# PSUM bank pools regrouped: the two single-bank tags folded into three-deep projection and score tags, with every user moved over

A Trainium2 kernel in Tile, reviewed for correctness before it was run.

## The reference

~~~python
import jax, jax.numpy as jnp
from jax import lax
import numpy as np
D_MODEL = 1024
BATCH = 1
SEQ = 512
DEPTH = 2
CHUNK = 64
EPS = 1e-6
A_HEADS = 4
A_WIDTH = D_MODEL
A_HEAD_DIM = A_WIDTH // A_HEADS
CONV_WIDTH = 4
B_HEADS = 8
B_WIDTH = D_MODEL
B_HEAD_DIM = B_WIDTH // B_HEADS
SB_BLOCK = 128
POOL_WINDOWS = (2, 4, 8, 16)
C_GROUPS = len(POOL_WINDOWS)
C_WIDTH = 2 * D_MODEL
C_GROUP_DIM = C_WIDTH // C_GROUPS
N_EVEN = (DEPTH + 1) // 2
N_ODD = DEPTH // 2
EVEN_SPLITS = [A_WIDTH] * 5 + [A_HEADS] * 2 + [B_WIDTH] * 4
EVEN_IN = sum(EVEN_SPLITS)
EVEN_OUT = A_WIDTH + B_WIDTH
ODD_IN = 2 * C_WIDTH
kernel_name = "hybrid_mlstm_stickbreak_pool_trunk"
def rmsnorm(x, g):
    xf = x.astype(jnp.float32)
    y = xf * lax.rsqrt(jnp.mean(xf * xf, axis=-1, keepdims=True) + EPS)
    return y * g.astype(jnp.float32)
def causal_dwconv(x, w):
    K = w.shape[0]
    S = x.shape[1]
    xp = jnp.pad(x, ((0, 0), (K - 1, 0), (0, 0)))
    return sum(xp[:, k:k + S] * w[k].astype(jnp.float32) for k in range(K))
def split_cols(u, sizes):
    idx = list(np.cumsum(sizes)[:-1])
    return jnp.split(u, idx, axis=-1)
def mlstm(q, k, v, ig, lf):
    Bn, S, H, dh = q.shape
    nc = S // CHUNK
    k = k * (dh ** -0.5)
    def chunks4(t):
        return t.reshape(Bn, nc, CHUNK, H, dh).transpose(1, 0, 3, 2, 4)
    def chunks3(t):
        return t.reshape(Bn, nc, CHUNK, H).transpose(1, 0, 3, 2)
    xs = (chunks4(q), chunks4(k), chunks4(v), chunks3(ig), chunks3(lf))
    tri = jnp.tril(jnp.ones((CHUNK, CHUNK), dtype=bool))
    def step(carry, inp):
        C, n, m = carry
        qc, kc, vc, ic, fc = inp
        b = jnp.cumsum(fc, axis=-1)
        Dm = jnp.where(tri, b[..., :, None] - b[..., None, :] + ic[..., None, :], -1e30)
        m_inter = b + m[..., None]
        m_t = jnp.maximum(m_inter, jnp.max(Dm, axis=-1))
        W = jnp.exp(Dm - m_t[..., None])
        Sc = jnp.einsum('bhtd,bhsd->bhts', qc, kc) * W
        s_inter = jnp.exp(m_inter - m_t)
        num = (jnp.einsum('bhts,bhsd->bhtd', Sc, vc)
               + s_inter[..., None] * jnp.einsum('bhvk,bhtk->bhtv', C, qc))
        den = jnp.sum(Sc, axis=-1) + s_inter * jnp.einsum('bhk,bhtk->bht', n, qc)
        h = num / jnp.maximum(jnp.abs(den), jnp.exp(-m_t))[..., None]
        g = b[..., -1]
        a = g[..., None] - b + ic
        m_new = jnp.maximum(g + m, jnp.max(a, axis=-1))
        decay = jnp.exp(g + m - m_new)
        wa = jnp.exp(a - m_new[..., None])
        C_new = decay[..., None, None] * C + jnp.einsum('bhs,bhsv,bhsk->bhvk', wa, vc, kc)
        n_new = decay[..., None] * n + jnp.einsum('bhs,bhsk->bhk', wa, kc)
        return (C_new, n_new, m_new), h
    init = (jnp.zeros((Bn, H, dh, dh), jnp.float32),
            jnp.zeros((Bn, H, dh), jnp.float32),
            jnp.zeros((Bn, H), jnp.float32))
    _, hs = lax.scan(step, init, xs)
    return hs.transpose(1, 0, 3, 2, 4).reshape(Bn, S, H * dh)
def stick_breaking(q, k, v):
    S, dh = q.shape[2], q.shape[3]
    scale = dh ** -0.5
    outs = []
    for blk in range(S // SB_BLOCK):
        q0 = blk * SB_BLOCK
        q1 = q0 + SB_BLOCK
        z = jnp.einsum('bhqd,bhkd->bhqk', q[:, :, q0:q1], k[:, :, :q1]) * scale
        mask = jnp.arange(q1)[None, :] < (q0 + jnp.arange(SB_BLOCK))[:, None]
        log_1mb = jnp.where(mask, jax.nn.log_sigmoid(-z), 0.0)
        after = lax.cumsum(log_1mb, axis=3, reverse=True) - log_1mb
        A = jnp.where(mask, jnp.exp(jax.nn.log_sigmoid(z) + after), 0.0)
        outs.append(jnp.einsum('bhqk,bhkd->bhqd', A, v[:, :, :q1]))
    return jnp.concatenate(outs, axis=2)
def multiscale_pool(p):
    S = p.shape[1]
    cs = jnp.cumsum(p, axis=1)
    cs0 = jnp.pad(cs, ((0, 0), (1, 0), (0, 0), (0, 0)))
    t = jnp.arange(S)
    outs = []
    for g, w in enumerate(POOL_WINDOWS):
        upper = cs0[:, 1:, g]
        lower = jnp.pad(cs0[:, :S + 1 - w, g], ((0, 0), (w - 1, 0), (0, 0)))
        cnt = jnp.minimum(t + 1, w).astype(jnp.float32)
        outs.append((upper - lower) / cnt[None, :, None] - p[:, :, g])
    return jnp.stack(outs, axis=2)
def head_norm(h, g, n_heads):
    Bn, S, W = h.shape
    hh = h.reshape(Bn, S, n_heads, W // n_heads)
    hh = hh * lax.rsqrt(jnp.mean(hh * hh, axis=-1, keepdims=True) + EPS)
    return hh.reshape(Bn, S, W) * g.astype(jnp.float32)
def even_layer(x, pre_g, post_g, w_in, conv_w, b_i, b_f, hn_g, w_out):
    Bn, S, _ = x.shape
    h = rmsnorm(x, pre_g)
    u = h @ w_in.astype(jnp.float32)
    qa, ka, va, oa, za, ia, fa, qb, kb, vb, zb = split_cols(u, EVEN_SPLITS)
    qk = jax.nn.silu(causal_dwconv(jnp.concatenate([qa, ka], axis=-1), conv_w))
    qa, ka = qk[..., :A_WIDTH], qk[..., A_WIDTH:]
    ig = ia + b_i.astype(jnp.float32)
    lf = jax.nn.log_sigmoid(fa + b_f.astype(jnp.float32))
    hs = (Bn, S, A_HEADS, A_HEAD_DIM)
    ha = mlstm(qa.reshape(hs), ka.reshape(hs), va.reshape(hs), ig, lf)
    ha = jax.nn.sigmoid(oa) * ha
    ya = head_norm(ha, hn_g, A_HEADS) * jax.nn.silu(za)
    def heads(t):
        return t.reshape(Bn, S, B_HEADS, B_HEAD_DIM).transpose(0, 2, 1, 3)
    hb = stick_breaking(heads(qb), heads(kb), heads(vb))
    hb = hb.transpose(0, 2, 1, 3).reshape(Bn, S, B_WIDTH)
    yb = hb * jax.nn.silu(zb)
    y = jnp.concatenate([ya, yb], axis=-1) @ w_out.astype(jnp.float32)
    return x + rmsnorm(y, post_g).astype(x.dtype)
def odd_layer(x, pre_g, post_g, w_in, pool_w, pool_scale, w_out):
    Bn, S, _ = x.shape
    h = rmsnorm(x, pre_g)
    u = h @ w_in.astype(jnp.float32)
    p, z = u[..., :C_WIDTH], u[..., C_WIDTH:]
    pooled = multiscale_pool(p.reshape(Bn, S, C_GROUPS, C_GROUP_DIM))
    mixed = jnp.einsum('bsgc,gce->bsge', pooled, pool_w.astype(jnp.float32))
    mixed = mixed.reshape(Bn, S, C_WIDTH) * pool_scale.astype(jnp.float32)
    y = (mixed * jax.nn.silu(z)) @ w_out.astype(jnp.float32)
    return x + rmsnorm(y, post_g).astype(x.dtype)
def setup_inputs(seed: int = 0) -> dict:
    key = jax.random.key(seed)
    ks = jax.random.split(key, 14)
    f32 = jnp.float32
    x = jax.random.normal(ks[0], (BATCH, SEQ, D_MODEL), f32)
    pre_norm_g = 1.0 + 0.02 * jax.random.normal(ks[1], (DEPTH, D_MODEL), f32)
    post_norm_g = 1.0 + 0.02 * jax.random.normal(ks[2], (DEPTH, D_MODEL), f32)
    w_in_ab = jax.random.normal(ks[3], (N_EVEN, D_MODEL, EVEN_IN), f32) * D_MODEL ** -0.5
    conv_qk = jax.random.normal(ks[4], (N_EVEN, CONV_WIDTH, 2 * A_WIDTH), f32) * CONV_WIDTH ** -0.5
    bias_i = 0.1 * jax.random.normal(ks[5], (N_EVEN, A_HEADS), f32)
    bias_f = 3.0 + 3.0 * jax.random.uniform(ks[6], (N_EVEN, A_HEADS), f32)
    head_norm_g = 1.0 + 0.02 * jax.random.normal(ks[7], (N_EVEN, A_WIDTH), f32)
    w_out_ab = jax.random.normal(ks[8], (N_EVEN, EVEN_OUT, D_MODEL), f32) * EVEN_OUT ** -0.5
    w_in_c = jax.random.normal(ks[9], (N_ODD, D_MODEL, ODD_IN), f32) * D_MODEL ** -0.5
    pool_w = jax.random.normal(ks[10], (N_ODD, C_GROUPS, C_GROUP_DIM, C_GROUP_DIM), f32) * C_GROUP_DIM ** -0.5
    pool_scale = 1.0 + 0.1 * jax.random.normal(ks[11], (N_ODD, C_WIDTH), f32)
    w_out_c = jax.random.normal(ks[12], (N_ODD, C_WIDTH, D_MODEL), f32) * C_WIDTH ** -0.5
    return {"x": x, "pre_norm_g": pre_norm_g, "post_norm_g": post_norm_g,
            "w_in_ab": w_in_ab, "conv_qk": conv_qk, "bias_i": bias_i, "bias_f": bias_f,
            "head_norm_g": head_norm_g, "w_out_ab": w_out_ab,
            "w_in_c": w_in_c, "pool_w": pool_w, "pool_scale": pool_scale, "w_out_c": w_out_c}
def reference(x, pre_norm_g, post_norm_g, w_in_ab, conv_qk, bias_i, bias_f, head_norm_g,
              w_out_ab, w_in_c, pool_w, pool_scale, w_out_c):
    for layer in range(DEPTH):
        if layer % 2 == 0:
            e = layer // 2
            x = even_layer(x, pre_norm_g[layer], post_norm_g[layer], w_in_ab[e], conv_qk[e],
                           bias_i[e], bias_f[e], head_norm_g[e], w_out_ab[e])
        else:
            o = layer // 2
            x = odd_layer(x, pre_norm_g[layer], post_norm_g[layer], w_in_c[o], pool_w[o],
                          pool_scale[o], w_out_c[o])
    return x
_drawn_inputs = setup_inputs
def setup_inputs(seed=0):
    import zlib
    import numpy as np
    out = dict(_drawn_inputs(seed))
    spreads = {}
    factors = {'post_norm_g': 2.75, 'bias_i': 8.0, 'head_norm_g': 4.288}
    for name, (base, spread) in spreads.items():
        noise = np.random.default_rng([zlib.crc32(name.encode()), seed]).standard_normal(out[name].shape)
        drawn = base * np.exp(spread * noise) if base else spread * noise
        out[name] = __import__('jax').numpy.asarray(drawn.astype(out[name].dtype))
    for name, factor in factors.items():
        out[name] = (out[name] * factor).astype(out[name].dtype)
    return out
~~~

## The kernel before

This version passed the check below.

Parts that the change does not touch are left out, as marked.

~~~python
from contextlib import ExitStack
import concourse.bass as bass
import concourse.tile as tile
from concourse import mybir
from concourse.masks import make_identity
F32 = mybir.dt.float32
F32R = mybir.dt.float32r
AF = mybir.ActivationFunctionType
ALU = mybir.AluOpType
PSUM = bass.MemoryType.PSUM
DRAM = bass.MemoryType.DRAM
NOSYNC = mybir.DependencyInfo(mybir.DependencyClass.NoSync, mybir.DependencyReason.DATA)
P = 128
S = 512
D = 1024
NB = S // P
NWARM = 12
WIDE = 4 * 264
EVEN = tuple(range(8, 16)) + tuple(range(8))
EVEN2 = EVEN[12:] + EVEN[:12]
ODD = tuple(range(16))
ODD2 = ODD[12:] + ODD[:12]
EPS = 1e-6
HA, HB = 4, 8
WINDOWS = (2, 4, 8, 16)
QA, KA, VA, OA, ZA, GI = 0, 1024, 2048, 3072, 4096, 5120
QB, KB, VB, ZB = 5128, 6152, 7176, 8200
ROW = (0, 512, 896, 1152)
EN = 1280
TABLE = {AF.Silu: "silu_and_others", AF.Sigmoid: "sigmoid_and_others",
         AF.Exp: "natural_log_exp_and_others", AF.Ln: "natural_log_exp_and_others",
         AF.Sqrt: "sqrt_and_others"}
def body(nc, tc, x, pre_g, post_g, w_in, conv, b_i, b_f, hn_g, w_out, w_in_c, pool_w,
         pool_scale, w_out_c, out):
    V, A, G, T = nc.vector, nc.scalar, nc.gpsimd, nc.tensor
    base = tc.tile_pool(name="base", bufs=1)
    psum = tc.tile_pool(name="psum", bufs=1, space=PSUM)
    dram = tc.tile_pool(name="dram", bufs=1, space=DRAM)
    with base as base, psum as psum, dram as dram:
        def bank(tag, bufs, name):
            return psum.tile([P, 512], F32, tag=tag, bufs=bufs, name=name)
        def pj(name): return bank("pj", 2, name)
        def sc(name): return bank("sc", 2, name)
        def ac(name): return bank("ac", 2, name)
        def xa(name): return bank("xa", 1, name)
        def xb(name): return bank("xb", 1, name)
        table = {"ins": None, "set": None}
        def link(i):
            if table["ins"] is not None:
                tc.add_manual_dep(i.ins, table["ins"].name, NOSYNC, reason="table order")
            table["ins"] = i.ins
        def act(dst, src, func, **kw):
            if table["set"] != TABLE[func]:
                table["set"] = TABLE[func]
                link(A.preload_act_table_set(TABLE[func]))
            link(A.activation(dst, src, func, **kw))
        low = {}
        def behind(i, name):
            tc.add_manual_dep(i.ins, low[name].ins.name, NOSYNC, reason="order of splits")
        def split(src, hi, lo):
            A.activation(hi, src, AF.Copy)
            return V.tensor_tensor(lo, src, hi.bitcast(F32), op=ALU.subtract)
        def whl(name):
            return (base.tile([P, WIDE], F32R, tag="wh", bufs=4, name=f"wh_{name}"),
                    base.tile([P, WIDE], F32R, tag="wl", bufs=4, name=f"wl_{name}"))
        def load(parts, a, n, name):
            w32 = base.tile([P, 8 * WIDE // 4], F32, tag="w32", bufs=2, name=f"w32_{name}")
            w = w32[:, :a * n].rearrange("p (a n) -> p a n", a=a)
            for eng, dst, src in parts(w):
                eng.dma_start(dst, src.rearrange("(a p) n -> p a n", p=P))
            return w
        def halves(w, name, into=None):
            a, n = w.shape[1], w.shape[2]
            wh, wl = (t[:, :a * n].rearrange("p (a n) -> p a n", a=a) for t in (into or whl(name)))
            low[name] = split(w, wh, wl)
            return wh, wl
        def mm3(dst, lhs, rhs, first, last, **kw):
            (ah, al), (bh, bl) = lhs, rhs
            T.matmul(dst, lhsT=ah, rhs=bh, start=first, stop=False, **kw)
            T.matmul(dst, lhsT=ah, rhs=bl, start=False, stop=False, **kw)
            T.matmul(dst, lhsT=al, rhs=bh, start=False, stop=last, **kw)
        hTh = base.tile([P, 8, S], F32R, name="hTh")
        hTl = base.tile([P, 8, S], F32R, name="hTl")
        cT = base.tile([P, NB, HA], F32, name="cT")
        xr = x[0].rearrange("(a p) d -> p a d", p=P)
        ydr = dram.tile([P, 16, S], F32, name="ydr")
        scope, opening = ExitStack(), ExitStack()
        at = scope.enter_context(tc.tile_pool(name="att", bufs=1))
        first = opening.enter_context(tc.tile_pool(name="first", bufs=1))
        xt0 = [first.tile([P, D], F32, name=f"xt0{i}") for i in range(4)]
        xs0 = [first.tile([P, D], F32, name=f"xs0{i}") for i in range(2)]
        gain0 = first.tile([P, D], F32, name="gain0")
        for n in range(2):
            nc.sync.dma_start(xt0[0][:, n * 512:n * 512 + 512], xr[:, 0, n * 512:n * 512 + 512])
        nc.sync.dma_start(gain0, pre_g[0].partition_broadcast(P))
        ident = base.tile([P, P], F32, name="ident")
        make_identity(nc, ident)
        warm = xa("warm")
        for i in range(NWARM):
            T.matmul(warm[:, :P], lhsT=ident, rhs=ident, start=True, stop=True)
        ones, neg, tri, mean256 = (base.tile([P, P], F32R, name=n)
                                   for n in ("ones", "neg", "tri", "mean256"))
        one = base.tile([P, P], F32, name="one")
        G.memset(one, 1.0)
        G.tensor_copy(ones, one)
        G.tensor_scalar(neg, one, -1.0, None, op0=ALU.mult)
        G.tensor_scalar(mean256, one, 1.0 / 256.0, None, op0=ALU.mult)
        G.affine_select(one, one, pattern=[[-1, P]], base=0, channel_multiplier=1,
                        compare_op=ALU.is_ge, fill=0.0)
        G.tensor_scalar(tri, one, -1.0, None, op0=ALU.mult)
        eps = base.tile([P, 1], F32, name="eps")
        G.memset(eps, EPS)
        invc = base.tile([P, 16], F32, name="invc")
        for t in range(16):
            G.memset(invc[:, t:t + 1], 1.0 / (t + 1))
        vrow = base.tile([88, P], F32, name="vrow")
        gb = base.tile([4, 2], F32, name="gb")
        vecs = base.tile([P, 88], F32, name="vecs")
        def vectors():
            A.dma_start(vrow[0:64], conv[0].rearrange("k (c p) -> (k c) p", p=P))
            A.dma_start(vrow[64:72], hn_g[0].rearrange("(c p) -> c p", p=P))
            A.dma_start(vrow[72:88], pool_scale[0].rearrange("(c p) -> c p", p=P))
            A.dma_start(gb[:, 0:1], b_i.rearrange("a b -> b a"))
            A.dma_start(gb[:, 1:2], b_f.rearrange("a b -> b a"))
            vps = xa("vps")
            T.transpose(vps[:, :88], vrow, ident[:88, :88])
            V.tensor_copy(vecs, vps[:, :88])
        def cw(k, c): return vecs[:, k * 16 + c:k * 16 + c + 1]
        def hg(c): return vecs[:, 64 + c:65 + c]
        def psc(c): return vecs[:, 72 + c:73 + c]
        def rstd(ss, name):
            q, o = (base.tile([P, 1], F32, tag="rs", bufs=6, name=f"{n}_{name}") for n in "qo")
            act(q, ss, AF.Sqrt, scale=1.0 / D, bias=eps)
            V.reciprocal(o, q)
            return o
        def prenorm(xt, xs, tt, gain, name, parts=1, keep=None):
            ss = base.tile([P, 1], F32, tag="ss", bufs=4, name=f"ss_{name}")
            if parts == 1:
                A.activation(xs, xt, AF.Square, accum_out=ss)
            else:
                s2 = base.tile([P, 2], F32, name=f"s2_{name}")
                for n in range(2):
                    cs = slice(n * 512, n * 512 + 512)
                    A.activation(xs[:, cs], xt[:, cs], AF.Square, accum_out=s2[:, n:n + 1])
                V.tensor_tensor(ss, s2[:, 0:1], s2[:, 1:2], op=ALU.add)
            r = rstd(ss, name)
            for half in range(2):
                hs = slice(half * 512, half * 512 + 512)
                V.scalar_tensor_tensor(xs[:, hs], xt[:, hs], r, gain[:, hs], op0=ALU.mult,
                                       op1=ALU.mult)
                tp = sc(f"tp{half}_{name}")
                for j in range(4):
                    k = half * 4 + j
                    T.transpose(tp[:, j * P:(j + 1) * P], xs[:, k * P:(k + 1) * P], ident)
                dst = (slice(None), slice(half * 4, half * 4 + 4), slice(tt * P, tt * P + P))
                tp = tp.rearrange("p (a n) -> p a n", a=4)
                split(tp, hTh[dst], hTl[dst])
# ... lines 158 to 166 left out
        def project2(src, name):
            for i, w in enumerate(col_load(src, name)):
                ps = pj(f"ps_{name}_{i}")
                col_proj(w(), ps)
                yield ps
# ... lines 172 to 174 left out
        def ws(pool, name): return pool.tile([P, 8, P], F32, tag="ws", bufs=3, name=name)
# ... lines 176 to 184 left out
                for (cs, p), (_, q) in zip(x, y):
                    if n in ("d3", "d1"):
                        i = V.tensor_tensor(raw[:, :, cs], p, q, op=ALU.subtract)
                    else:
                        i = V.scalar_tensor_tensor(raw[:, :, cs], p, -1.0, q, op0=ALU.mult,
                                                   op1=ALU.subtract)
                    if order:
                        behind(i, order[len(made)])
                made[n] = [(cs, raw[:, :, cs]) for cs, _ in b11]
                hs[n] = [four(tile(f"{n}{e}")) for e in "hl"]
                split(raw, *hs[n])
            return hs
        def strassen2(pool, hs, src, name, dsts, silu=False):
            w = load(lambda t: [(nc.sync, t, src)], 8, 256, name)
            a11, a12, a21, a22 = (w[:, 4 * k:4 * k + 4, m * P:m * P + P]
                                  for m in range(2) for k in range(2))
            sums = [ws(pool, f"ws{i}_{name}") for i in range(2)]
            s1, s2, s3, s4 = sums[0][:, 4:], sums[0][:, :4], sums[1][:, :4], sums[1][:, 4:]
            first = halves(w[:, :, :P], f"{name}_a")
            V.tensor_tensor(s1, a21, a22, op=ALU.add)
            V.tensor_tensor(s2, s1, a11, op=ALU.add)
            second = halves(sums[0], f"{name}_b")
            V.tensor_tensor(s3, a11, a21, op=ALU.add)
            V.tensor_tensor(s4, a12, s2, op=ALU.add)
            third = halves(sums[1], f"{name}_c")
            fourth = halves(a22, f"{name}_d")
            def product(ps, wt, k0, b, start, stop):
                (wh, wl), (bh, bl) = wt, hs[b]
                for k in range(4):
                    mm3(ps, (wh[:, k0 + k], wl[:, k0 + k]), (bh[:, k], bl[:, k]),
                        start and k == 0, stop and k == 3, skip_group_check=True)
            def part(i): return pool.tile([P, 256], F32, tag="part", bufs=3, name=f"pt{i}_{name}")
            pa, pb, pe = (f(f"ps{n}_{name}")[:, :256] for f, n in ((pj, "a"), (xa, "b"), (xb, "e")))
            t1, t2, t5 = part(1), part(2), part(5)
            product(pa, first, 0, "11", True, True)
            A.activation(t1, pa, AF.Copy)
            product(pb, first, 4, "21", True, True)
            V.tensor_tensor(dsts[0][:, :256], pb, t1, op=ALU.add)
            product(pa, second, 0, "n2", False, True)
            A.activation(t2, pa, AF.Copy)
            product(pe, second, 4, "d1", True, True)
            A.activation(t5, pe, AF.Copy)
            product(pa, third, 0, "d3", False, True)
            V.scalar_tensor_tensor(dsts[1][:, 256:], pa, -1.0, t5, op0=ALU.mult, op1=ALU.subtract)
            product(pe, third, 4, "22", False, True)
            V.tensor_tensor(dsts[0][:, 256:], pe, t2, op=ALU.add)
            product(pa, fourth, 0, "t4", False, True)
            if silu:
                act(dsts[0], dsts[0], AF.Silu)
                act(dsts[1][:, 256:], dsts[1][:, 256:], AF.Silu)
                act(dsts[1][:, :256], pa, AF.Silu, scale=-1.0)
            else:
                A.activation(dsts[1][:, :256], pa, AF.Copy, scale=-1.0)
        def qkt(name): return at.tile([P, S], F32R, tag="qk", bufs=11, name=name)
        def tmp(name): return at.tile([P, S], F32, tag="tmp", bufs=7, name=name)
        def phi(name): return at.tile([P, S], F32R, tag="phi", bufs=4, name=name)
        def plo(name): return at.tile([P, S], F32R, tag="plo", bufs=4, name=name)
        def ozt(name): return at.tile([P, S], F32, tag="oz", bufs=7, name=name)
        def vtile(name):
            return (at.tile([P, NB, 256], F32R, tag="vh", bufs=2, name=f"vh_{name}"),
                    at.tile([P, NB, 256], F32R, tag="vl", bufs=2, name=f"vl_{name}"))
        v01 = [vtile(f"vb{h}") for h in range(2)]
        w01, h32 = [], []
        def values01(tt):
            ps = pj(f"psv01_{tt}")
            ts = slice(tt * P, tt * P + P)
            for k in range(8):
# ... lines 252 to 274 left out
        gates = at.tile([P, NB, 8], F32, name="gates")
        rdr = dram.tile([4, EN + S], F32, name="rdr")
        def gate_rows():
            def blk(t): return t.rearrange("p (a n) -> p a n", a=NB)
            f0, ig, b = (ozt(f"gr{i}")[0:4] for i in range(3))
            gr = at.tile([P, EN + S], F32, tag="bc", bufs=1, name="gr")
            rows, en = gr[0:4, :EN], gr[0:4, EN:]
            t1 = gr[0:4, :S]
            ips, fps = sc("ips"), sc("fps")
            for tt in range(NB):
                T.transpose(ips[0:4, tt * P:tt * P + P], gates[:, tt, 0:4], ident)
# ... lines 286 to 299 left out
            for B in range(NB):
                V.tensor_scalar(cr[:, B], blk(g)[:, B], last[B], None, op0=ALU.add)
            cps = sc("cps")
            for B in range(NB):
                T.transpose(cps[:, 4 * B:4 * B + 4], cr[:, B], ident[:4, :4])
# ... lines 305 to 314 left out
            tot = base.tile([4, 1], F32, name="tot")
# ... lines 316 to 338 left out
            h, l = qkt(f"h_{name}"), qkt(f"l_{name}")
            V.tensor_copy(h, acc)
            V.tensor_tensor(l, acc, h.bitcast(F32), op=ALU.subtract)
            return h, l
        def values(col, name, with_gates=False):
            vh, vl = vtile(name)
            n = 264 if with_gates else 256
            def parts(t):
                yield nc.sync, t[:, :, :256], w_in[0, :, col:col + 256]
                if with_gates:
                    yield A, t[:, :, 256:], w_in[0, :, GI:GI + 8]
            w8 = load(parts, 8, n, name)
            w = [halves(w8[:, 4 * j:4 * j + 4], f"{name}{j}") for j in range(2)]
            for tt in range(NB):
                ps = pj(f"psv_{name}{tt}")
                for k in range(8):
                    wh, wl = w[k // 4]
                    ts = slice(tt * P, tt * P + P)
                    mm3(ps[:, :n], (hTh[:, k, ts], hTl[:, k, ts]),
                        (wh[:, k % 4], wl[:, k % 4]), k == 0, k == 7)
                split(ps[:, :256], vh[:, tt], vl[:, tt])
                if with_gates:
                    V.tensor_copy(gates[:, tt], ps[:, 256:n])
            return vh, vl
        def raw2(col, name):
            out = []
            for i, ps in enumerate(project2(w_in[0, :, col:col + 256], name)):
                out.append(ozt(f"r_{name}_{i}"))
                A.activation(out[-1], ps, AF.Copy)
            return out
        def mlstm(h, q, k, v, bc):
            num = [ac(f"num{h}{j}") for j in range(2)]
            den = xa(f"den{h}")
            for si in range(NB):
                t0 = P * si
                n0 = min(t0, 256)
                s = sc(f"s{h}{si}")
                for j in range(2):
                    mm3(s[:, n0:], tuple(a[:, t0:t0 + P] for a in k[j]),
                        tuple(a[:, n0:] for a in q[j]), j == 0, j == 1)
                w = tmp(f"w{h}{si}")
                act(w[:, t0:], bc[:, ROW[si]:ROW[si] + S - t0], AF.Exp,
                    bias=cT[:, si, h:h + 1])
                V.scalar_tensor_tensor(w[:, t0:], s[:, t0:], 1.0 / 16.0, w[:, t0:],
                                       op0=ALU.mult, op1=ALU.mult)
                ph, pl = phi(f"ph{h}{si}"), plo(f"pl{h}{si}")
                if n0 < t0:
                    G.memset(ph[:, n0:t0].bitcast(F32), 0.0)
                    G.memset(pl[:, n0:t0].bitcast(F32), 0.0)
                split(w[:, t0:], ph[:, t0:], pl[:, t0:])
                first, last = si == 0, si == NB - 1
                for j in range(2):
                    mm3(num[j][:, n0:], tuple(a[:, si, j * P:j * P + P] for a in v),
                        (ph[:, n0:], pl[:, n0:]), first, last)
                if si == 0:
                    total = w
                else:
                    G.tensor_tensor(total[:, t0:], total[:, t0:], w[:, t0:], op=ALU.add)
            ph, pl = phi(f"dh{h}"), plo(f"dl{h}")
            split(total, ph, pl)
            T.matmul(den, lhsT=ones, rhs=ph, start=True, stop=False)
            T.matmul(den, lhsT=ones, rhs=pl, start=False, stop=True)
            return num, den
        def mlstm_den(h, den, bc):
            dd = tmp(f"dd{h}")
            A.activation(dd, den, AF.Abs)
            V.tensor_tensor(dd, dd, bc[:, EN:], op=ALU.max)
            A.activation(dd, dd, AF.Square, scale=EPS ** 0.5)
            return dd
        def mlstm_out(h, num, dd, o, z):
            mn = xb(f"mn{h}")
            for j in range(2):
                act(o[j], o[j], AF.Sigmoid)
            us, squares = [], []
            for j in range(2):
                us.append(tmp(f"u{h}{j}"))
                squares.append(tmp(f"u2{h}{j}"))
                V.tensor_tensor(us[j], num[j], o[j], op=ALU.mult)
                A.activation(squares[j], us[j], AF.Square)
            V.tensor_tensor(squares[0], squares[0], squares[1], op=ALU.add)
            ph, pl = phi(f"uh{h}"), plo(f"ul{h}")
            split(squares[0], ph, pl)
            T.matmul(mn, lhsT=mean256, rhs=ph, start=True, stop=False)
            T.matmul(mn, lhsT=mean256, rhs=pl, start=False, stop=True)
            V.tensor_tensor(dd, mn, dd, op=ALU.add)
            act(dd, dd, AF.Sqrt)
            V.reciprocal(dd, dd)
            for j in range(2):
                c = 2 * h + j
                act(z[j], z[j], AF.Silu)
                V.scalar_tensor_tensor(us[j], us[j], hg(c), dd, op0=ALU.mult, op1=ALU.mult)
                V.tensor_tensor(z[j], us[j], z[j], op=ALU.mult)
                G.dma_start(ydr[:, c], z[j])
        KW = dict(skip_group_check=True)
        class Stick:
            def __init__(self, h, q, k, v, vc, o):
                self.h, self.q, self.k, self.v, self.vc, self.o = h, q, k, v, vc, o
                self.sp, self.zp = {}, {}
            def scores(self, si, tag):
                t0 = P * si
                n0 = min(t0, 256)
                self.zp[si] = zp = tag(f"z{self.h}{si}")
                mm3(zp[:, n0:], tuple(a[:, t0:t0 + P] for a in self.k),
# ... lines 442 to 494 left out
            def close(self, z):
                V.tensor_tensor(z, self.o, z, op=ALU.mult)
                G.dma_start(ydr[:, 8 + self.h], z)
        def stick_pair(pair, tags):
            def first(si, t):
                for s, tag in zip(pair, t):
                    s.scores(si, tag)
                for s in pair:
                    s.soft_exp(si)
                for s in pair:
                    s.soft_ln(si)
            def second(si):
                for s in pair:
                    s.sums(si)
                for s in pair:
                    s.weigh(si)
            for si in range(NB - 1, -1, -1):
# ... lines 512 to 515 left out
        def heads_b(u):
# ... lines 517 to 525 left out
            v = v01[u] if u < 2 else values(VB + 256 * u, f"vb{u}", u == 2)
            return [Stick(2 * u + j, q[j], k[j], v, j * P, ac(f"o{2 * u + j}"))
                    for j in range(2)]
        def out_tile(steps, ps, a):
# ... lines 530 to 555 left out
            for i, c in enumerate(order):
                if i % 2 == 0:
                    fetch(i + 2)
                    y = ready if i == 0 and ready else y_split(raw[i], tiles(f"{name}{half}{c}"))
                w = (held or {}).get(c)
                if w is None:
                    if i % 2 == 0:
                        w2 = load(lambda t: [(nc.sync, t, wsrc[c * P:c * P + 256])], 2, D,
                                  f"wo_{name}{half}{c}")
                    w = halves(w2[:, c % 2:c % 2 + 1], f"wo_{name}{half}{c}", (into or {}).get(c))
                if c in (into or {}) or i >= 12:
                    kept[c] = w
                step = (w, y[c % 2], i == 15, i == 0)
                if stag is None or i < stag:
                    for a in range(2):
                        out_tile([step], ps, a)
                else:
                    late.append(step)
            if late:
                for a in range(2):
                    out_tile(late, ps, a)
                    after(a)
            return kept
        for u in range(HB // 2):
            pair = heads_b(u)
            if u == 0:
                opening.close()
                sums = scope.enter_context(tc.tile_pool(name="sums", bufs=1))
                hs = activation_sums(at, lambda k, n: [(slice(P * i, P * i + P), h32[2 * n + i][k])
                                                       for i in range(2)],
                                     lambda n: sums.tile([P, D], F32R, name=n),
                                     ("v01", "kb0_0", "kb0_1", "kb0_1"))
            stick_pair(pair, ((sc, sc), (xa, xb)))
            z = raw2(ZB + 256 * u, f"zb{u}")
            if u == 2:
                den_floor = gate_rows()
            if u == 3:
                den_floor()
            for j in range(2):
                act(z[j], z[j], AF.Silu)
                pair[j].close(z[j])
        for h in range(HA):
            if h == 0:
                v = values(VA, "va0")
            q, k = ([conv_silu(ps, co + 2 * h + j, f"{off}_{2 * h + j}") for j, ps in
                     enumerate(project2(w_in[0, :, off + 256 * h:off + 256 * h + 256],
                                        f"qa{off}_{h}"))] for off, co in ((QA, 0), (KA, 8)))
            bc = at.tile([P, EN + S], F32, tag="bc", bufs=1, name=f"bc{h}")
            nc.sync.dma_start(bc, rdr[h].partition_broadcast(P))
            for s in range(NB):
                t = bc[:, ROW[s]:ROW[s] + P]
                G.affine_select(t, t, pattern=[[1, P]], base=0, channel_multiplier=-1,
                                compare_op=ALU.is_ge, fill=-1e30)
            if h:
                v = values(VA + 256 * h, f"va{h}")
            num, den = mlstm(h, q, k, v, bc)
            dd = mlstm_den(h, den, bc)
            o, z = ([ozt(f"r_{n}{h}_{j}") for j in range(2)] for n in ("oa", "za"))
            if h == HA - 1:
                ready = y_split(y_back(tmp)(0, EVEN[0]), (qkt("yh_early"), qkt("yl_early")))
            for t, off, n in ((o, OA, "oa"), (z, ZA, "za")):
                strassen2(at, hs, w_in[0, :, off + 256 * h:off + 256 * h + 256], f"{n}{h}", t)
            mlstm_out(h, num, dd, o, z)
        ps0 = [[sc("op00"), sc("op01")], [pj("op10"), pj("op11")]]
        held = out_steps(w_out[0], y_back(tmp), 0, ps0, lambda n: (qkt(f"yh_{n}"), qkt(f"yl_{n}")), "e", EVEN,
                         ready=ready)
        soon = base.tile([P, 8 * WIDE // 4], F32, tag="w32", bufs=2, name="soon")
        early = [y_back(lambda n, i=i: soon[:, i * S:i * S + S])(1, EVEN2[2 * i]) for i in range(2)]
        scope.close()
        def post(ps, sq, gain, res, dst, name, store=None):
            ss = base.tile([P, 2], F32, tag="ss2", bufs=2, name=f"ss2_{name}")
# ... lines 627 to 630 left out
            s1 = base.tile([P, 1], F32, tag="ss", bufs=4, name=f"s1_{name}")
            V.tensor_tensor(s1, ss[:, 0:1], ss[:, 1:2], op=ALU.add)
            r = rstd(s1, f"po_{name}")
            for n in range(2):
                cs = slice(n * 512, n * 512 + 512)
                V.scalar_tensor_tensor(dst[:, cs], dst[:, cs], r, res[:, cs], op0=ALU.mult,
                                       op1=ALU.add)
                if store is not None:
                    nc.sync.dma_start(store[:, cs], dst[:, cs])
        with tc.tile_pool(name="odd", bufs=1) as od:
            def gains(g, name):
                t = big(name)
                nc.sync.dma_start(t, g.partition_broadcast(P))
                return t
            def big(name, dtype=F32): return od.tile([P, D], dtype, tag="big", bufs=8, name=name)
            def ytiles(n):
                return (od.tile([P, S], F32R, tag="phi", bufs=5, name=f"yh_{n}"),
                        od.tile([P, S], F32R, tag="plo", bufs=5, name=f"yl_{n}"))
            load_y = y_back(lambda n: od.tile([P, S], F32, tag="sz", bufs=4, name=n))
            def back(half, c): return early[1] if c == EVEN2[2] else load_y(half, c)
            ready = y_split(early[0], ytiles("first"))
            xn = od.tile([P, NB, D], F32, name="xn")
            y32 = od.tile([P, 16, S], F32, name="y32")
            gpo, gpr = gains(post_g[0], "g_post0"), gains(pre_g[1], "g_pre1")
            def finish_even(ps, tt):
                xt = big(f"xe{tt}")
                nc.sync.dma_start(xt, xr[:, tt])
                t = big(f"xse{tt}")
                post(ps, t, gpo, xt, xn[:, tt], f"e{tt}")
                n0 = tt % 2 * P
                prenorm(xn[:, tt], t, tt, gpr, f"p1{tt}", 1,
                        lambda i: y32[:, tt // 2 * 8 + 4 * i:tt // 2 * 8 + 4 * i + 4, n0:n0 + P])
            for a in range(2):
                finish_even(ps0[a], a)
            ps1 = [[xa("op20"), xb("op21")], [ac("op30"), ac("op31")]]
            out_steps(w_out[0], back, 1, ps1, ytiles, "e", EVEN2, held, None, ready, 14,
                      lambda a: finish_even(ps1[a], 2 + a))
            def quarter(k, n): return [(slice(0, 256), y32[:, 8 * n + 4 * k:8 * n + 4 * k + 4, 0:256])]
            for g, w in enumerate(WINDOWS):
                pooled = []
                cur4 = []
                for j in range(4):
                    c = 4 * g + j
                    cur = od.tile([P, 16 + S], F32, tag="win", bufs=6, name=f"p_{c}")
                    G.memset(cur[:, :16], 0.0)
                    cur4.append(cur)
                wsrc = [w_in_c[0, :, 512 * g + 256 * i:512 * g + 256 * i + 256] for i in range(2)]
                if g == 0:
                    wj = [t() for i in range(2) for t in col_load(wsrc[i], f"p{g}{i}")]
                    for j, n0 in ((j, n0) for n0 in (0, 256) for j in range(4)):
                        ps = pj(f"ps_p{4 * g + j}_{n0}")
                        col_proj(wj[j], ps, n0, n0 + 256)
                        A.activation(cur4[j][:, 16 + n0:16 + n0 + 256], ps[:, n0:n0 + 256], AF.Copy)
                else:
                    for i in range(2):
                        strassen2(od, hs, wsrc[i], f"p{g}{i}", [t[:, 16:] for t in cur4[2 * i:2 * i + 2]])
                for j in range(4):
                    c = 4 * g + j
                    cur = cur4[j]
                    p32 = cur[:, 16:]
                    sm = od.tile([P, 16 + S], F32, tag="win", bufs=6, name=f"s_{c}")[:, 16:]
                    if w == 2:
                        V.tensor_tensor(sm, p32, cur[:, 15:15 + S], op=ALU.add)
                    else:
                        V.tensor_tensor_scan(sm, p32, cur[:, 16 - w:16 + S - w], 0.0, ALU.add,
                                             ALU.subtract)
                    e = w - 1
# ... lines 698 to 701 left out
                    ph = od.tile([P, S], F32R, tag="phi", bufs=5, name=f"pph{c}")
                    pl = od.tile([P, S], F32R, tag="plo", bufs=5, name=f"ppl{c}")
                    split(sm, ph, pl)
                    pooled.append((ph, pl))
                sz = []
                for i in range(2):
                    zsrc = w_in_c[0, :, 2048 + 512 * g + 256 * i:2304 + 512 * g + 256 * i]
                    pair = [od.tile([P, S], F32, tag="sz", bufs=4, name=f"sz{4 * g + 2 * i + j}")
                            for j in range(2)]
                    if g == 0:
                        for j, ps in enumerate(project2(zsrc, f"z{g}{i}")):
                            act(pair[j], ps, AF.Silu)
                    else:
                        strassen2(od, hs, zsrc, f"z{g}{i}", pair, True)
                    sz.extend(pair)
                if g == 0:
                    hs = activation_sums(od, quarter, lambda n: big(n, F32R))
                w4 = load(lambda t: [(nc.sync, t, pool_w[0, g])], 4, 512, f"pw{g}")
                pw = [halves(w4[:, 2 * i:2 * i + 2], f"pw{g}{i}") for i in range(2)]
                for e in range(4):
                    c = 4 * g + e
                    ps = ac(f"mx{c}")
                    for k in range(4):
                        wh, wl = pw[k // 2]
                        mm3(ps, (wh[:, k % 2, e * P:e * P + P], wl[:, k % 2, e * P:e * P + P]),
                            pooled[k], k == 0, k == 3)
                    V.scalar_tensor_tensor(y32[:, c], ps, psc(c), sz[e], op0=ALU.mult, op1=ALU.mult)
            gpo1 = gains(post_g[1], "g_post1")
            def y_odd(half, c): return y32[:, c:c + 2, half * 256:half * 256 + 256]
            outr = out[0].rearrange("(a p) d -> p a d", p=P)
            def finish_odd(ps, tt):
                t, q = big(f"xo{tt}"), big(f"xq{tt}")
                post(ps, q, gpo1, xn[:, tt], t, f"o{tt}", outr[:, tt])
            ps0 = [[xa("oq00"), xb("oq01")], [sc("oq10"), sc("oq11")]]
            into = {c: tuple(t[:, 2 * i:2 * i + 2].rearrange("p a n -> p (a n)") for t in (hTh, hTl))
                    for i, c in enumerate(ODD[8:12])}
            held = out_steps(w_out_c[0], y_odd, 0, ps0, ytiles, "o", ODD, into=into)
            for a in range(2):
                finish_odd(ps0[a], a)
            ps1 = [[pj("oq20"), pj("oq21")], [ac("oq30"), ac("oq31")]]
            out_steps(w_out_c[0], y_odd, 1, ps1, ytiles, "o", ODD2, held, None, None, 12,
                      lambda a: finish_odd(ps1[a], 2 + a))
_INS = ["x", "pre_norm_g", "post_norm_g", "w_in_ab", "conv_qk", "bias_i", "bias_f",
        "head_norm_g", "w_out_ab", "w_in_c", "pool_w", "pool_scale", "w_out_c"]
_OUTS = [((1, 512, 1024), "float32")]
def kernel(**inputs):
    import numpy as _np
    import concourse.bacc as _bacc
    from concourse.bass_utils import run_bass_kernel_spmd as _run
    nc = _bacc.Bacc("TRN2", target_bir_lowering=False, num_devices=1,
                    dynamic_dma_scratch_size=1024)
    arrays, args = {}, []
    for n in _INS:
        a = _np.ascontiguousarray(inputs[n])
        arrays[f"in_{n}"] = a
        args.append(nc.dram_tensor(f"in_{n}", a.shape, mybir.dt.from_np(a.dtype),
                                   kind="ExternalInput").ap())
    for i, (s, d) in enumerate(_OUTS):
        args.append(nc.dram_tensor(f"out_{i}", s, mybir.dt.from_np(_np.dtype(d)),
                                   kind="ExternalOutput").ap())
    with tile.TileContext(nc, schedule_with_timeline_sim=True) as tc:
        body(nc, tc, *args)
    r = _run(nc, [arrays], core_ids=[0])
    return r.results[0]["out_0"]
~~~

## The change

The eight PSUM banks were split over five tags, two of which held a single bank each. The change folds those two banks into the general tags, so that `pj` and `sc` each have three slots and `ac` keeps two. Projections, Strassen products and score tiles can then rotate over a deeper ring and overlap more evacuation with matmul work. The former users of the single-bank tags (warm-up, vector transpose, two of the three Strassen products' tiles, mLSTM denominators and means, stick-breaking scores, output accumulators) take a bank from `sc` or `pj` instead.

~~~diff
--- before.py
+++ after.py
@@ -38,13 +38,11 @@
     dram = tc.tile_pool(name="dram", bufs=1, space=DRAM)
     with base as base, psum as psum, dram as dram:
         def bank(tag, bufs, name):
             return psum.tile([P, 512], F32, tag=tag, bufs=bufs, name=name)
-        def pj(name): return bank("pj", 2, name)
-        def sc(name): return bank("sc", 2, name)
+        def pj(name): return bank("pj", 3, name)
+        def sc(name): return bank("sc", 3, name)
         def ac(name): return bank("ac", 2, name)
-        def xa(name): return bank("xa", 1, name)
-        def xb(name): return bank("xb", 1, name)
         table = {"ins": None, "set": None}
         def link(i):
             if table["ins"] is not None:
                 tc.add_manual_dep(i.ins, table["ins"].name, NOSYNC, reason="table order")
@@ -94,9 +92,9 @@
             nc.sync.dma_start(xt0[0][:, n * 512:n * 512 + 512], xr[:, 0, n * 512:n * 512 + 512])
         nc.sync.dma_start(gain0, pre_g[0].partition_broadcast(P))
         ident = base.tile([P, P], F32, name="ident")
         make_identity(nc, ident)
-        warm = xa("warm")
+        warm = sc("warm")
         for i in range(NWARM):
             T.matmul(warm[:, :P], lhsT=ident, rhs=ident, start=True, stop=True)
         ones, neg, tri, mean256 = (base.tile([P, P], F32R, name=n)
                                    for n in ("ones", "neg", "tri", "mean256"))
@@ -121,9 +119,9 @@
             A.dma_start(vrow[64:72], hn_g[0].rearrange("(c p) -> c p", p=P))
             A.dma_start(vrow[72:88], pool_scale[0].rearrange("(c p) -> c p", p=P))
             A.dma_start(gb[:, 0:1], b_i.rearrange("a b -> b a"))
             A.dma_start(gb[:, 1:2], b_f.rearrange("a b -> b a"))
-            vps = xa("vps")
+            vps = sc("vps")
             T.transpose(vps[:, :88], vrow, ident[:88, :88])
             V.tensor_copy(vecs, vps[:, :88])
         def cw(k, c): return vecs[:, k * 16 + c:k * 16 + c + 1]
         def hg(c): return vecs[:, 64 + c:65 + c]
@@ -213,9 +211,9 @@
                 for k in range(4):
                     mm3(ps, (wh[:, k0 + k], wl[:, k0 + k]), (bh[:, k], bl[:, k]),
                         start and k == 0, stop and k == 3, skip_group_check=True)
             def part(i): return pool.tile([P, 256], F32, tag="part", bufs=3, name=f"pt{i}_{name}")
-            pa, pb, pe = (f(f"ps{n}_{name}")[:, :256] for f, n in ((pj, "a"), (xa, "b"), (xb, "e")))
+            pa, pb, pe = (f(f"ps{n}_{name}")[:, :256] for f, n in ((pj, "a"), (pj, "b"), (pj, "e")))
             t1, t2, t5 = part(1), part(2), part(5)
             product(pa, first, 0, "11", True, True)
             A.activation(t1, pa, AF.Copy)
             product(pb, first, 4, "21", True, True)
@@ -367,9 +365,9 @@
                 A.activation(out[-1], ps, AF.Copy)
             return out
         def mlstm(h, q, k, v, bc):
             num = [ac(f"num{h}{j}") for j in range(2)]
-            den = xa(f"den{h}")
+            den = sc(f"den{h}")
             for si in range(NB):
                 t0 = P * si
                 n0 = min(t0, 256)
                 s = sc(f"s{h}{si}")
@@ -405,9 +403,9 @@
             V.tensor_tensor(dd, dd, bc[:, EN:], op=ALU.max)
             A.activation(dd, dd, AF.Square, scale=EPS ** 0.5)
             return dd
         def mlstm_out(h, num, dd, o, z):
-            mn = xb(f"mn{h}")
+            mn = sc(f"mn{h}")
             for j in range(2):
                 act(o[j], o[j], AF.Sigmoid)
             us, squares = [], []
             for j in range(2):
@@ -584,9 +582,9 @@
                 hs = activation_sums(at, lambda k, n: [(slice(P * i, P * i + P), h32[2 * n + i][k])
                                                        for i in range(2)],
                                      lambda n: sums.tile([P, D], F32R, name=n),
                                      ("v01", "kb0_0", "kb0_1", "kb0_1"))
-            stick_pair(pair, ((sc, sc), (xa, xb)))
+            stick_pair(pair, ((sc, sc), (sc, sc)))
             z = raw2(ZB + 256 * u, f"zb{u}")
             if u == 2:
                 den_floor = gate_rows()
             if u == 3:
@@ -661,9 +659,9 @@
                 prenorm(xn[:, tt], t, tt, gpr, f"p1{tt}", 1,
                         lambda i: y32[:, tt // 2 * 8 + 4 * i:tt // 2 * 8 + 4 * i + 4, n0:n0 + P])
             for a in range(2):
                 finish_even(ps0[a], a)
-            ps1 = [[xa("op20"), xb("op21")], [ac("op30"), ac("op31")]]
+            ps1 = [[sc("op20"), pj("op21")], [ac("op30"), ac("op31")]]
             out_steps(w_out[0], back, 1, ps1, ytiles, "e", EVEN2, held, None, ready, 14,
                       lambda a: finish_even(ps1[a], 2 + a))
             def quarter(k, n): return [(slice(0, 256), y32[:, 8 * n + 4 * k:8 * n + 4 * k + 4, 0:256])]
             for g, w in enumerate(WINDOWS):
@@ -731,9 +729,9 @@
             outr = out[0].rearrange("(a p) d -> p a d", p=P)
             def finish_odd(ps, tt):
                 t, q = big(f"xo{tt}"), big(f"xq{tt}")
                 post(ps, q, gpo1, xn[:, tt], t, f"o{tt}", outr[:, tt])
-            ps0 = [[xa("oq00"), xb("oq01")], [sc("oq10"), sc("oq11")]]
+            ps0 = [[sc("oq00"), sc("oq01")], [sc("oq10"), pj("oq11")]]
             into = {c: tuple(t[:, 2 * i:2 * i + 2].rearrange("p a n -> p (a n)") for t in (hTh, hTl))
                     for i, c in enumerate(ODD[8:12])}
             held = out_steps(w_out_c[0], y_odd, 0, ps0, ytiles, "o", ODD, into=into)
             for a in range(2):
~~~

## The check

The check is the build for the chip, then a run in the instruction-level simulator with its race detector on. The run must end, and the outputs must be finite and agree with the reference within bounds. The ways it can end:

A. it passes
B. a data race: two accesses to the same memory (SBUF, PSUM or DRAM) that nothing orders, a PSUM bank conflict among them
C. a semaphore race: a wait that different increments can meet, or an increment or clear that is not ordered with a wait and can change what the wait sees
D. deadlock or hang: instructions wait on each other for ever, whether the build finds the cycle, the simulator stops, or the run times out
E. NaN or inf turns up in an output or on the way
F. wrong values: finite, but they differ from the reference by more than the check allows
G. a read of memory that was never written or still holds another tile's data, or an access out of bounds
H. the build refuses the kernel: no space, an operand or instruction that the hardware rules do not allow, or a check of the builder such as low-precision accumulation
I. the chip stops the program with an error

## The review, before the run

**Capacity.** Each tile is `[P, 512]` F32, one 2 KiB bank. The count was 2+2+2+1+1 = 8 and is now 3+3+2 = 8. The Trainium skill's PSUM page gives eight banks per partition, so the pools fit.

**Strassen products.** `pa`, `pb` and `pe` all come from `pj`, three tiles on three slots. Their first writes come in the order a, b, e. Their evacuations (`t1`, `dsts[0]`, `t5` and so on) need no fourth `pj` tile. The next call waits for releases that depend only on this call. The `start=False` products accumulate in a bank that no other group opens meanwhile. Safe.

**mLSTM.** `den` is first written after every `s{h}{si}`, and each `s` is released by its `scalar_tensor_tensor`. `mn` follows after `den`. At most three `sc` tiles are needed. Safe.

**Warm-up, `vps`, prenorm.** These are short-lived `sc` tiles; `vps` and prenorm's `tp` have local readers, and `warm` is never read. Safe.

**Output accumulators.**
- Even half 0 holds sc, sc, pj, pj, which leaves one `sc` for the `tp` transposes of `finish_even`.
- Even half 1 holds sc, pj, ac, ac, and its finish still has two `sc` slots.
- Odd half 0 holds three `sc` and one `pj`. Odd half 1 takes the other two `pj` and both `ac`.
- All of these fit.

**Stick-breaking pair (least trust).** `stick_pair(pair, ((sc, sc), (sc, sc)))` keeps the shape of the old argument: two generations of two score tiles each. The old tags gave four distinct banks: two `sc`, one `xa`, one `xb`. Now all four draw on three slots.

The split into `first` and `second` and the two tag pairs point to a software pipeline. The four hidden lines after `for si in range(NB - 1, -1, -1):` would be `first(si, …)`, then `second(si + 1)` if there is an earlier block, then a closing `second(0)`. On that reading the order is first(3), first(2), second(3), first(1), second(2) and so on.

A score tile does not die in `first`. `self.zp[si] = zp` stores it so that `sums` can accumulate the negated suffix sums into it and `weigh` can take its exponential. Two generations are therefore live together.

The slots for u = 0 go as follows:
1. first(3) writes z0_3 and z1_3, so two `sc` slots are taken.
2. first(2) writes z0_2, so the third is taken.
3. first(2) needs a fourth slot for z1_2. The oldest holder is z0_3, whose last reader is the `Exp` in weigh(3).

Reordering alone might rescue this, because sums(3) is ready and does not depend on z1_2. However, `act` passes every table function through `link`, which does `tc.add_manual_dep(i.ins, table["ins"].name, …)`. This makes all `Exp` and `Ln` activations one chain in code order.

The `Exp` of weigh(3) must follow both `Ln` of first(2). The `Ln` for head 1 needs its `Exp`, that `Exp` needs z1_2's matmul, and that matmul needs the slot of z0_3. z0_3 is released only by the `Exp` of weigh(3). The cycle closes: z1_2 → slot of z0_3 → weigh(3) → link chain → soft_exp(2) of head 1 → z1_2. No slot frees, and the scheduler should report it while the kernel is built.

The escape would be hidden code that runs `second(si)` right after `first(si)`. That would make the alternating tag pairs pointless. The second would leave an `Exp` free to drift past a table load.

**Races and values.** Slot reuse is ordered by Tile's releases, and no arithmetic or operand changes. No new unwritten read appears: `n0` and the slices are untouched.

Chances: A 9%, B 1%, C 1%, D 85%, E 0.5%, F 1%, G 1%, H 1%, I 0.5%.

Forecast: D

## The result

The version deadlocked.

~~~text
DeadlockException: Deadlock detected!
Tile z12_594 (needed by I-595, InstMatmult from kernel.py::77) is waiting for a slot of tag 'sc' of pool 'psum' (bufs=3); all of that tag's slots are held by z02_588, z03_567, z13_573.
Tile qbl11_944 (needed by I-946, InstTensorScalarPtr from kernel.py::519) is waiting for a slot of tag 'qk' of pool 'att' (bufs=11); all of that tag's slots are held by kbh00_496, kbh01_529, kbl00_497, kbl01_530, qbh00_428, qbh01_461, qbh10_910, qbh11_943, qbl00_429, qbl01_462, qbl10_911.
Tile ps_zb1_0_1260 (needed by I-1265, InstMatmult from kernel.py::77) is waiting for a slot of tag 'pj' of pool 'psum' (bufs=3); all of that tag's slots are held by ps_kb1_0_949, ps_kb1_1_982, ps_qb1_1_914.
Tile wh_kb2_0_1400 (needed by I-1402, InstActivation from kernel.py::59) is waiting for a slot of tag 'wh' of pool 'base' (bufs=4); all of that tag's slots are held by wh_qb2_0_1332, wh_qb2_1_1365, wh_zb1_0_1261, wh_zb1_1_1292.
Tile w32_zb2_1833 (needed by I-1834, InstDMACopy from kernel.py::68) is waiting for a slot of tag 'w32' of pool 'base' (bufs=2); all of that tag's slots are held by w32_kb2_1397, w32_vb2_1467.
If the tiles on a line above must be live at the same time, raise bufs= for their tag or give some of them another tag.
  line 760, in kernel: with tile.TileContext(nc, schedule_with_timeline_sim=True) as tc:
~~~

## The repair

A later version passed the same check. Against the failing version:

~~~diff
--- before.py
+++ after.py
@@ -360,19 +360,18 @@
             return vh, vl
         def raw2(col, name):
             out = []
             for i, ps in enumerate(project2(w_in[0, :, col:col + 256], name)):
                 out.append(ozt(f"r_{name}_{i}"))
                 A.activation(out[-1], ps, AF.Copy)
             return out
         def mlstm(h, q, k, v, bc):
             num = [ac(f"num{h}{j}") for j in range(2)]
-            den = sc(f"den{h}")
             for si in range(NB):
                 t0 = P * si
                 n0 = min(t0, 256)
                 s = sc(f"s{h}{si}")
                 for j in range(2):
                     mm3(s[:, n0:], tuple(a[:, t0:t0 + P] for a in k[j]),
                         tuple(a[:, n0:] for a in q[j]), j == 0, j == 1)
                 w = tmp(f"w{h}{si}")
                 act(w[:, t0:], bc[:, ROW[si]:ROW[si] + S - t0], AF.Exp,
@@ -388,18 +387,19 @@
                 for j in range(2):
                     mm3(num[j][:, n0:], tuple(a[:, si, j * P:j * P + P] for a in v),
                         (ph[:, n0:], pl[:, n0:]), first, last)
                 if si == 0:
                     total = w
                 else:
                     G.tensor_tensor(total[:, t0:], total[:, t0:], w[:, t0:], op=ALU.add)
             ph, pl = phi(f"dh{h}"), plo(f"dl{h}")
             split(total, ph, pl)
+            den = sc(f"den{h}")
             T.matmul(den, lhsT=ones, rhs=ph, start=True, stop=False)
             T.matmul(den, lhsT=ones, rhs=pl, start=False, stop=True)
             return num, den
         def mlstm_den(h, den, bc):
             dd = tmp(f"dd{h}")
             A.activation(dd, den, AF.Abs)
             V.tensor_tensor(dd, dd, bc[:, EN:], op=ALU.max)
             A.activation(dd, dd, AF.Square, scale=EPS ** 0.5)
             return dd
@@ -487,36 +487,32 @@
                 if n0 < t0:
                     G.memset(ph[:, n0:t0].bitcast(F32), 0.0)
                     G.memset(pl[:, n0:t0].bitcast(F32), 0.0)
                 split(w[:, t0:], ph[:, t0:], pl[:, t0:])
                 mm3(self.o[:, n0:], tuple(t[:, si, self.vc:self.vc + P] for t in self.v),
                     (ph[:, n0:], pl[:, n0:]), si == NB - 1, si == 0, **KW)
             def close(self, z):
                 V.tensor_tensor(z, self.o, z, op=ALU.mult)
                 G.dma_start(ydr[:, 8 + self.h], z)
-        def stick_pair(pair, tags):
-            def first(si, t):
-                for s, tag in zip(pair, t):
-                    s.scores(si, tag)
+        def stick_pair(pair):
+            def first(s, si):
+                s.scores(si, sc)
+                s.soft_exp(si)
+                s.soft_ln(si)
+            for si in range(NB - 1, -1, -1):
                 for s in pair:
-                    s.soft_exp(si)
-                for s in pair:
-                    s.soft_ln(si)
-            def second(si):
-                for s in pair:
-                    s.sums(si)
-                for s in pair:
-                    s.weigh(si)
-            for si in range(NB - 1, -1, -1):
-                first(si, tags[si % 2])
-                if si < NB - 1:
-                    second(si + 1)
-            second(0)
+                    first(s, si)
+                    if si < NB - 1:
+                        s.sums(si + 1)
+                        s.weigh(si + 1)
+            for s in pair:
+                s.sums(0)
+                s.weigh(0)
         def heads_b(u):
             q, k = [], []
             for j, ps in enumerate(project2(w_in[0, :, QB + 256 * u:QB + 256 * u + 256], f"qb{u}")):
                 q.append((qkt(f"qbh{u}{j}"), qkt(f"qbl{u}{j}")))
                 A.activation(q[j][0], ps, AF.Copy, scale=P ** -0.5)
                 V.scalar_tensor_tensor(q[j][1], ps, P ** -0.5, q[j][0].bitcast(F32),
                                        op0=ALU.mult, op1=ALU.subtract)
             for j, ps in enumerate(project2(w_in[0, :, KB + 256 * u:KB + 256 * u + 256], f"kb{u}")):
                 k.append((qkt(f"kbh{u}{j}"), qkt(f"kbl{u}{j}")))
@@ -577,19 +573,19 @@
         for u in range(HB // 2):
             pair = heads_b(u)
             if u == 0:
                 opening.close()
                 sums = scope.enter_context(tc.tile_pool(name="sums", bufs=1))
                 hs = activation_sums(at, lambda k, n: [(slice(P * i, P * i + P), h32[2 * n + i][k])
                                                        for i in range(2)],
                                      lambda n: sums.tile([P, D], F32R, name=n),
                                      ("v01", "kb0_0", "kb0_1", "kb0_1"))
-            stick_pair(pair, ((sc, sc), (sc, sc)))
+            stick_pair(pair)
             z = raw2(ZB + 256 * u, f"zb{u}")
             if u == 2:
                 den_floor = gate_rows()
             if u == 3:
                 den_floor()
             for j in range(2):
                 act(z[j], z[j], AF.Silu)
                 pair[j].close(z[j])
         for h in range(HA):
~~~

## Which parts matter

Each of these was run through the same check:

- only the part of the repair at lines 397 to 397 (from `T.matmul(den, lhsT=ones, rhs=ph, start=True, stop=False)`) of the failing version: deadlocked, as before
- the repair without its part at lines 369 to 369 (from `den = sc(f"den{h}")`) of the failing version: passed the check

## Why

The fault is the call `stick_pair(pair, ((sc, sc), (sc, sc)))`, together with `bank("sc", 3, name)`. The score loop keeps four score tiles alive at once, and the tag has three slots.

The failing version's loop is printed in the repair diff. Each trip runs `first(si, tags[si % 2])`, then `second(si + 1)` if `si < NB - 1`, and a final `second(0)` follows the loop. Tiles are named `z{self.h}{si}`. For the pair of heads 0 and 1 the code order is:

1. Trip 3 takes z03 and z13, two slots. No `second` runs on this trip.
2. Trip 2 runs `first(2)`. It takes z02, the third slot, and then asks for z12.
3. `second(3)` comes next. Its `sums` and `weigh` calls are what would finish with z03 and z13.

So the waiter, z12, comes before the work that would release z03 and z13. z02 is still needed by `second(2)`, which comes later still. The tool names the same waiter and holders: z12_594 waits for `sc`, held by z02_588, z03_567 and z13_573. Before the change z03 and z13 came from `xa` and `xb`, which `tags[si % 2]` picks for odd blocks, and z02 and z12 came from the two `sc` slots, so the four tiles had four banks.

Reordering did not help. `link` puts every `act` call into one chain in code order. If the exponentials in `soft_exp` and `weigh` go through `act`, the one in `weigh(3)` stands behind head 1's block-2 exponential, which needs z12. That closes the cycle. The bodies of `soft_exp`, `sums` and `weigh` are mostly left out, so which of their instructions gives up the slot, and that this chain is what holds it back, are inferences.

The other four lines fit as consequences:
- `qk`: eight of the eleven holders are the q and k tiles of u = 0, whose scores are unfinished. The waiter, qbl11, belongs to u = 1, later in the code.
- `pj`: ps_qb1_1 is a holder because the instruction that writes qbl11 reads it. The waiter, ps_zb1_0, is later still.
- `wh` and `w32`: the waiters are tiles of u = 2, again later.

The repair leaves all these `bufs` as they are and passes.

The cure is the new `stick_pair(pair)`, with its call site and the per-head `first(s, si)`. In trip 2, head 0 takes z02 as the third tile. It then runs `s.sums(si + 1)` and `s.weigh(si + 1)`, which finish z03 before head 1 asks for z12. After head 1's `weigh`, z02 and z12 remain. Trips 1 and 0 repeat this, so the peak is three. In the activation chain the work that frees z03 now comes before the work that needs z12. This cures the fault and does not merely silence the check: `sc` still has three slots, and the need has fallen to three.

The move of `den` is not the cure. The added allocation just before its matmuls, run alone, deadlocked as before. The repair without the deletion of the early `den = sc(f"den{h}")` passed. In both runs the later call rebinds `den`, so the tile of the early call is never written. By the rule that a tile gets its slot at its first write, the early call then takes no bank. The `stick_pair` edits without either `den` edit were not run. By the same rule they should be enough.

Raising `sc` to four instead would make nine banks unless another tag gave one up. Not run.

## On a chip

The kernel never became a program, because the slot deadlock was found while it was being built, so nothing of this version could run on a chip. The shortage is nevertheless real: if the same order were built with hand-written waits on three banks, its instructions would wait on each other for ever. This rests on the code, the inferred chain and the tool message, and on the Trainium skill's "Debugging Trainium Hangs" page, which names unsatisfiable waits as a cause of hangs.

## The review in hindsight

The review was right. The step that decided it was asking how long a score tile lives. It took `self.zp[si] = zp` as a sign that the tile outlives `first`, and it read the two tag pairs as two generations alive together. It then counted "first(2) needs a fourth slot for z1_2", which is the tool's first line, with the same three holders.

It also asked whether reordering could rescue the order and answered with the `link` chain. Without that, a bare count of four tiles on three slots would not have shown a deadlock.

Its guess at the left-out loop, with a closing `second(0)`, matches the lines printed in the repair. Its statement that z0_3 is "released only by the `Exp` of weigh(3)" is firmer than the printed code allows, and the result does not test that detail.

Its finding that the early `den` call does no harm, since `den` is first written after every `s{h}{si}`, follows from the slot rule but was not tested: in the run that kept that call and passed, the later call rebinds `den`, so the early tile is never written.

## What to carry to other kernels

When PSUM tags are merged, a total that still fits the eight banks proves little: count the peak of live tiles for each tag in code order, across trips of a pipelined loop. Tiles that used to have tags of their own may have been one of the two generations of such a loop. If the release comes later in the code than the next request, check whether a manual order such as an activation chain keeps the releasing work from moving ahead. Reordering the loop so that an older tile is finished before a further one is requested can lower the peak without another bank.
